# A change to a kernel

A Trainium2 kernel in raw Bass. Each change is traced through the code before it is run; then its result is given, and at the end why.

## The inputs

From the reference program:

~~~python
D_MODEL = 1024
BATCH = 1
SEQ = 256
DEPTH = 2
HEAD_DIM = 64
LRU_WIDTH = D_MODEL // 2
LRU_BLOCKS = LRU_WIDTH // HEAD_DIM
SB_HEADS = D_MODEL // 256
FOX_HEADS = D_MODEL // 256
SB_WIDTH = SB_HEADS * HEAD_DIM
FOX_WIDTH = FOX_HEADS * HEAD_DIM
D_MIX = LRU_WIDTH + SB_WIDTH + FOX_WIDTH
CONV_WIDTH = 4
LRU_C = 8.0
D_FF = 2816
Q_BLOCK = 128
N_SUB = 3
EPS = 1e-6
SPLIT_SIZES = (LRU_WIDTH, LRU_WIDTH,
               SB_WIDTH, SB_WIDTH, SB_WIDTH,
               FOX_WIDTH, FOX_WIDTH, FOX_WIDTH,
               FOX_HEADS)
N_IN = sum(SPLIT_SIZES)
SPLIT_POINTS = tuple(int(v) for v in np.cumsum(SPLIT_SIZES)[:-1])
CHUNK = 64
NEG_INF = -1e30
N_MIXERS = 4
GROUP_W = D_MODEL // N_MIXERS
D_MIX_2 = N_MIXERS * GROUP_W
POOL_WINDOWS = (2, 4, 8, 16)
N_POOL_GROUPS = len(POOL_WINDOWS)
POOL_GROUP = GROUP_W // N_POOL_GROUPS
CA_HEADS = GROUP_W // HEAD_DIM
CA_LEFT_CHUNKS = 8
CA_MAX_REL = 256
CA_REL_SIZE = CHUNK + CA_MAX_REL
SA_HEADS = GROUP_W // HEAD_DIM
def setup_inputs(seed=0):
    out = dict(first_inputs(seed))
    for name, value in second_inputs(seed + 1).items():
        if name != "x":
            out[name + "_2"] = value
    return out
def setup_inputs(seed=0):
    import zlib
    import numpy as np
    out = dict(_drawn_inputs(seed))
    spreads = {}
    factors = {'b_rgate': 8.0,
     'b_igate': 8.0,
     'g_mix_2': 3.311,
     'pool_scale_2': 4.66,
     'ca_rel_2': 2.877,
     'mla_g_cq_2': 8.0,
     'mla_g_ckv_2': 7.61,
     'g_group_2': 4.321,
     'g_ffn_2': 4.576}
    for name, (base, spread) in spreads.items():
        noise = np.random.default_rng([zlib.crc32(name.encode()), seed]).standard_normal(out[name].shape)
        drawn = base * np.exp(spread * noise) if base else spread * noise
        out[name] = jnp.asarray(drawn.astype(out[name].dtype))
    for name, factor in factors.items():
        out[name] = (out[name] * factor).astype(out[name].dtype)
    return out
~~~

## The kernel

This version passes the check below. Parts that the changes do not touch are left out, as marked.

~~~python
from contextlib import ExitStack
import numpy as np
import concourse.bass as bass
from concourse import mybir
F32 = mybir.dt.float32
F32R = mybir.dt.float32r
ALU = mybir.AluOpType
ACT = mybir.ActivationFunctionType
AX = mybir.AxisListType
D = 1024
S = 256
KD = 8
NF = 22
EPS = 1e-6
# ... lines 15 to 22 left out
def columns(spec):
    at, out = 0, {}
    for name, n in spec:
        out[name] = at
        at += n
# ... lines 28 to 34 stand in the diff
for _l in range(2):
    VEC_SPEC += [(f"bada{_l}", 72), (f"gnorm{_l}", 24), (f"convw{_l}", 16), (f"convb{_l}", 4), (f"br{_l}", 4),
                 (f"bi{_l}", 4), (f"gmix{_l}", 8), (f"gqk{_l}", 2), (f"bf{_l}", 1),
                 (f"bmod{_l}", 48), (f"g2mix{_l}", 8), (f"gcq{_l}", 2), (f"gckv{_l}", 1),
                 (f"ggroup{_l}", 8), (f"gffn{_l}", 8), (f"wf{_l}", 32)]
VEC, NVEC = columns(VEC_SPEC)
SUBS = [("ffn", 0, 0), ("mix1", 0, 1), ("ffn", 0, 2), ("ffn", 1, 0), ("mix1", 1, 1), ("ffn", 1, 2),
        ("mix2", 0, 0), ("ffn", 0, 1), ("mix2", 1, 0), ("ffn", 1, 1)]
NSUB = len(SUBS)
# ... lines 44 to 47 left out
FFN_AT = {n: j for j, n in enumerate(n for n in range(NSUB) if SUBS[n][0] == "ffn")}
# ... lines 49 to 58 left out
def ada_halves(n, t):
    halves = range(2 * ADA_N[n])
    ticks = NF - 3 if n == NSUB - 1 else NTICK["ffn"] - 3
    return [half_panel(n, q) for q in halves if 3 + q * ticks // len(halves) == t]
def build(nc, A):
    ctx = ExitStack()
    with ctx:
# ... lines 66 to 69 left out
        PS = ctx.enter_context(nc.psum_tensor("PS", [128, 8, 512], F32))
# ... lines 71 to 79 left out
        SQ = sb("SQ", [128, KD, S])
# ... lines 81 to 84 left out
        VC = sb("VC", [128, NVEC])
        MOD = sb("MOD", [128, 240])
        AB = sb("AB", [128, 88])
        SM_ = sb("SMALL", [128, 188])
# ... lines 89 to 101 left out
        s_astep, s_dstep = sem("s_astep"), sem("s_dstep")
        s_xr, s_xg, s_xgl, s_fss, s_frs, s_fa, s_fd = (sem("s_" + k) for k in ("xr", "xg", "xgl", "fss", "frs", "fa", "fd"))
        s_cc, s_shift, s_row, s_flip = (sem("s_" + k) for k in ("cc", "shift", "row", "flip"))
        s_xt, s_x0, s_sq, s_ss, s_r = sem("s_xt"), sem("s_x0"), sem("s_sq"), sem("s_ss"), sem("s_r")
        s_xn, s_hh, s_hl = sem("s_xn"), sem("s_hh"), sem("s_hl")
        s_ab, s_yh, s_yl, s_psum, s_free, s_early = (sem("s_" + k) for k in ("ab", "yh", "yl", "psum", "free", "early"))
# ... lines 108 to 113 left out
        s_asc, s_amx, s_aex = sem("s_asc"), sem("s_amx"), sem("s_aex")
        s_atr, s_apt, s_apv = sem("s_atr"), sem("s_apt"), sem("s_apv")
# ... lines 116 to 130 left out
        def const(name, n=None, rows=128):
            n = n or dict(CONST_SPEC)[name]
            return CN[0:rows, CONST[name]:CONST[name] + n]
        def vec(name, i=0, n=1):
            return VC[:, VEC[name] + i:VEC[name] + i + n]
        ident, ones, bd, ntri, partner, rev, causal, nones = (const(n) for n in (
            "ident", "ones", "bd", "ntri", "partner", "rev", "causal", "nones"))
        eps = const("eps")
        ident1 = identr[:, :].bitcast(F32)
        one = const("one")
# ... lines 141 to 254 left out
        stat = [SM_[:, 32 + 16 * i:48 + 16 * i] for i in range(4)]
        spl = SM_[:, 96:112]
        rs0, rs1 = SM_[:, 0:2], SM_[:, 2:4]
# ... lines 258 to 310 left out
        def _(e):
# ... lines 312 to 317 left out
            for p, (kind, i, j) in enumerate(loads):
# ... lines 319 to 332 left out
                if kind == "ada":
                    name, k = ada_source(i)
                    e.dma_start(ring[:, p % NSLOT, :], A[name][k][:, D * j:D * j + D]).then_inc(s_slot[p % NSLOT], 16)
# ... lines 336 to 350 left out
        def _(e):
# ... lines 352 to 357 left out
            for buf in (FQ, FK, LX[:, :, 0:3]):
                e.memset(buf, 0.0).then_inc(s_zero1, 1)
            e.wait_ge(s_zero1, 2)
# ... lines 361 to 367 stand in the diff
                    e.tensor_tensor(SQ[:, c, :], SQ[:, c - 1, :], SQ[:, c, :], ALU.add).then_inc(s_psum, 1)
            def softplus():
                z, x, s_, q_, p_ = SM_[:, 128:136], SM_[:, 136:144], SM_[:, 164:172], SM_[:, 172:180], SM_[:, 180:188]
                count = 0
                def step(ins):
                    nonlocal count
                    count += 1
                    ins.then_inc(s_pstep, 1)
                    e.wait_ge(s_pstep, count)
                def ts(out, a, c1, c2, op0, op1=None):
                    return e.tensor_scalar(out, a, c1, c2, op0) if op1 is None else e.tensor_scalar(out, a, c1, c2, op0, op1)
# ... lines 379 to 382 left out
                step(ts(p_, q_, 1.0 / 15, 1.0 / 13, ALU.mult, ALU.add))
                for m in (11, 9, 7, 5, 3, 1):
                    step(e.tensor_tensor(p_, p_, q_, ALU.mult))
                    step(ts(p_, p_, 1.0 / m, None, ALU.add))
                step(e.tensor_tensor(p_, p_, s_, ALU.mult))
                step(ts(p_, p_, 2.0, None, ALU.mult))
                step(e.tensor_tensor(p_, p_, z, ALU.add))
                for l in range(2):
                    ts(spl[:, 8 * l:8 * l + 4], p_[:, 4 * l:4 * l + 4], 8.0, None, ALU.mult)
                    ts(spl[:, 8 * l + 4:8 * l + 8], p_[:, 4 * l:4 * l + 4], -8.0, None, ALU.mult)
                    last = ts(SM_[:, 156 + l:157 + l], vec(f"gqk{l}"), 0.125, None, ALU.mult)
# ... lines 394 to 400 left out
                def step(ins):
                    nonlocal count
                    count += 1
                    ins.then_inc(s_pwide, 1)
                    e.wait_ge(s_pwide, count)
# ... lines 406 to 426 left out
            for n, (kind, l, _) in enumerate(SUBS):
# ... lines 428 to 444 left out
                if n == 5:
                    e.wait_ge(s_zero2, 8)
# ... lines 447 to 454 stand in the diff
                return e.matmul(out, lhsT, rhs, start=start, stop=stop, skip_group_check=skip)
            def narrow(out, moving):
# ... lines 457 to 486 left out
            def sum_squares(m):
                e.wait_ge(s_psum, 7 * m)
                if m > 1:
                    e.wait_ge(s_r, m - 1)
                mm(PS[:, 6, 0:256], ones, SQ[:, KD - 1, :]).then_inc(s_ss, 1)
# ... lines 492 to 592 left out
            def turned_back(c):
                e.wait_ge(*((s_xg, c + 1) if c < KD - 1 else (s_xgl, 1)))
                for t in range(2):
                    last = e.transpose(PS[:, (6 if c < 4 else 0) + t, 128 * (c % 4):128 * (c % 4) + 128], XG[:, c, 128 * t:128 * t + 128], ident1)
# ... lines 597 to 607 stand in the diff
                for i in range(KD * kt):
                    c, k, g = i // kt, i % kt, i % 8
                    h = h0 + i // 8
# ... lines 611 to 624 left out
                        last.then_inc(s_half, 1)
                    elif k == kt - 1:
                        last.then_inc(s_op, 1)
# ... lines 628 to 638 stand in the diff
                for f in range(NF):
                    if f >= 5:
                        e.wait_ge(s_glu, NF * j + f - 4)
# ... lines 642 to 648 left out
            def mixer1(n):
                l = SUBS[n][1]
                a0, r0, p0, o0 = ATT0[n], TR0[n], PROJ0[n], OUT0[n]
# ... lines 652 to 687 left out
                def fox_turn(t):
                    e.wait_ge(s_aex, a0 + t + 1)
                    for kt in range(t + 1):
                        r = t + kt
                        if r == 2:
                            e.wait_ge(s_apt, r0 + 1)
# ... lines 694 to 696 left out
                def fox_values():
                    e.wait_ge(s_apt, r0 + 3)
                    e.wait_ge(s_proj, p0 + 9)
                    e.wait_ge(s_gnr, l + 1)
                    for t in range(2):
# ... lines 702 to 705 left out
                        last.then_inc(s_apv, 1)
                def stick_scores(p):
# ... lines 708 to 711 left out
                    for j in range(2):
                        rows = slice(64 * j, 64 * j + 64)
                        mm(PS[:, 2 + 2 * p + j, 256:384], SBK[rows, p, 128:256], SBQ[rows, p, 128:256],
                           start=False, stop=False, skip=True).then_inc(s_z, 1)
# ... lines 716 to 734 left out
                def recurrence_sums():
                    e.wait_ge(s_apt, r0 + 2)
# ... lines 737 to 777 left out
            def mixer2(n):
                l = SUBS[n][1]
                h0 = 2 * UNIT0[n]
                a0, r0, p0, o0 = ATT0[n], TR0[n], PROJ0[n], OUT0[n]
# ... lines 782 to 827 left out
                def latent_sums():
                    e.wait_ge(s_msq, l + 1)
                    for t in range(2):
                        for k in range(2):
                            mm(PS[:, 6, 256 + t:257 + t], MSQ[:, k, 128 * t:128 * t + 128], one, start=k == 0, stop=k == 1)
                    mm(PS[:, 6, 0:256], ones, MSQ[:, 2, :]).then_inc(s_mss, 1)
# ... lines 834 to 841 left out
                        last = mm(PS[:, 7, 256 * j:256 * j + 256], CKV[:, 128 * j:128 * j + 128], wv)
                    last.then_inc(s_mv, 1)
                def scores_free(a):
# ... lines 845 to 853 stand in the diff
                    for kt in range(t + 1):
                        last = mm(s4[:, h // 2, h % 2, 128 * kt:128 * kt + 128],
                                  table[kt][:, h, 128 * (t - kt):128 * (t - kt) + 128], rev, start=False, stop=kt == t, skip=True)
                    return last
                def sa_score(a, t):
                    m = 128 * (t + 1)
                    scores_free(a)
                    e.wait_ge(s_sel, 2 * l + t + 1)
                    s4 = score_pair(2, t)
                    for j in range(2):
                        mm(s4[:, :, j, :], identr[:, :], WKR[t][:, :].rearrange("p (o k) -> p o k", o=1).to_broadcast([128, 2, m]),
                           start=True, stop=False, skip=True)
                    for h in range(4):
                        rows = slice(64 * (h % 2), 64 * (h % 2) + 64)
                        mm(s4[:, h // 2, h % 2, :], SAQ[rows, h // 2, 128 * t:128 * t + 128], SAK[rows, 0:m], start=False, stop=False, skip=True)
# ... lines 869 to 871 left out
                def ca_score(a, t):
                    scores_free(a)
                    s4 = score_pair(2, t)
                    for h in range(4):
                        rows = slice(64 * (h % 2), 64 * (h % 2) + 64)
                        mm(s4[:, h // 2, h % 2, :], CAQ[rows, h // 2, 128 * t:128 * t + 128], CAK[rows, h // 2, 0:128 * (t + 1)],
                           start=h < 2, stop=False, skip=True)
                    for h in range(4):
                        last = toe(s4, t, h, TCA)
                    last.then_inc(s_asc, 1)
                def turn(a, t, r):
                    e.wait_ge(s_aex, a + 1)
                    for kt in range(t + 1):
                        if r + kt >= r0 + 2:
                            e.wait_ge(s_apt, r + kt - 1)
                        for h in range(4):
# ... lines 888 to 902 stand in the diff
                    e.wait_ge(s_pmixg, l + 1)
                    e.wait_ge(s_o, o)
                    for j in range(2):
# ... lines 906 to 911 left out
                def of_sa(kt, h):
# ... lines 913 to 935 left out
                def beside_caq():
                    mla_score(a0 + 1, 1)
                    e.wait_ge(s_relu, 6 * (l + 1))
                    turn(a0, 0, r0)
                def beside_cav():
                    turn(a0 + 1, 1, r0 + 1)
# ... lines 942 to 944 left out
                def beside_cak():
# ... lines 946 to 948 left out
                    attend(a0 + 2, 0, r0 + 4, o0 + 4, of_sa)
                    turned_out(n, o0 + 2)
                columns(n, 7, 1, 6, beside_caq)
                attend(a0, 0, r0 + 1, o0, of_mla)
                tokens(n, 8, 0, 7, beside_cav)
                attend(a0 + 1, 1, r0 + 3, o0 + 2, of_mla)
                turned_out(n, o0)
                turn(a0 + 2, 0, r0 + 3)
                columns(n, 9, 1, 8, beside_cak)
                turned_out(n, o0 + 3)
                turn(a0 + 3, 1, r0 + 4)
# ... lines 960 to 966 stand in the diff
                    5: (lambda: turned_out(n, o0 + 6),),
                    6: (lambda: turned_out(n, o0 + 7),),
# ... lines 969 to 972 left out
            for k in range(KD):
                last = e.transpose(PS[:, k // 4, 128 * (k % 4):128 * (k % 4) + 128], vec("c", k).to_broadcast([128, 128]), ident)
            last.then_inc(s_cspread, 1)
            e.wait_ge(s_xload, 16)
            def turned_in(rows, c, b):
                for t in range(2):
                    q = 256 * (c % 2) + 128 * t
                    last = e.transpose(PS[:, b, q:q + 128], rows[:, t, 128 * c:128 * c + 128], ident)
# ... lines 981 to 1013 left out
        def _(e):
            count = {"step": 0, "half": 0}
            def step(ins):
                count["step"] += 1
                ins.then_inc(s_astep, 1)
                e.wait_ge(s_astep, count["step"])
            def lnexp():
                e.preload_act_table_set(LNEXP)
            def hi_half(i):
# ... lines 1023 to 1029 left out
                e.activation(half_of(i)[0], slot_of(("half", i, 0))[:, 0:w], ACT.Copy).then_inc(s_hi, 1)
# ... lines 1031 to 1033 left out
            def gained(m, c):
# ... lines 1035 to 1039 left out
                e.activation(HH[:, c, 0:S], X[:, c, :], ACT.Copy, scale=AB[:, 8 * m + c:8 * m + c + 1]).then_inc(s_yh, 1)
            def square(m, c):
                e.activation(SQ[:, c, :], X[:, c, :], ACT.Square).then_inc(s_sq, 1)
            def norm(m):
# ... lines 1044 to 1046 left out
                e.activation(R[:, :], R[:, :], ACT.Exp, scale=-0.5).then_inc(s_r, 1)
# ... lines 1048 to 1056 left out
            def renewed(n, c):
# ... lines 1058 to 1068 left out
                if n + 1 == NSUB and c < KD - 1:
                    e.activation(XG[:, c, :], X[:, c, :], ACT.Copy, scale=vec("gfinal", c)).then_inc(s_xg, 1)
# ... lines 1071 to 1076 left out
            def ffn(n):
                j = FFN_AT[n]
                def rounded(f):
                    e.wait_ge(s_glu, NF * j + f + 1)
                    e.activation(AH[:, f, :], G6[:, 3 + f % 3, :], ACT.Copy).then_inc(s_ah, 1)
# ... lines 1082 to 1090 left out
                for f in range(2 if n > 0 else 0, NF):
# ... lines 1092 to 1099 left out
                    if n == 0 and f == 16:
                        e.wait_ge(s_const_rest, 16)
                        for exact, k in ((identr, "ident"), (causalr, "causal"), (sbposr, "sbpos")):
                            e.activation(exact[:, :], const(k), ACT.Copy).then_inc(s_exact, 1)
# ... lines 1104 to 1119 left out
            def tile_scale(n, o):
                ss, rs = SM_[:, 112 + o % 2:113 + o % 2], SM_[:, 114 + o % 2:115 + o % 2]
                e.wait_ge(s_o, o + 1)
                step(e.activation(JK, OT[o % 4], ACT.Square, accum_out=ss))
                step(e.activation(ss, ss, ACT.Ln, bias=eps, scale=1.0 / 256))
                e.activation(rs, ss, ACT.Exp, scale=-0.5).then_inc(s_oss, 1)
            def tile_out(n, o):
                at, t = OTILES[SUBS[n][0]][o - OUT0[n]]
                e.wait_ge(s_ot, o + 1)
                for c in range(2):
                    last = e.activation(YH[:, at + c, 128 * t:128 * t + 128], PS[:, turn_bank(n, o), 256 + 128 * c:384 + 128 * c], ACT.Copy,
                                        scale=vec(gains_of(n), at + c))
                last.then_inc(s_oh, 1)
            def mixer1(n):
                l = SUBS[n][1]
                u0, h0 = UNIT0[n], 2 * UNIT0[n]
                a0, r0, p0, o0 = ATT0[n], TR0[n], PROJ0[n], OUT0[n]
                def projected(u, out, b, scale=1.0):
                    e.wait_ge(s_half, h0 + 2 * u + 2)
                    e.activation(out, pair(b), ACT.Copy, scale=scale).then_inc(s_proj, 1)
                def gate_out(i):
                    e.wait_ge(s_gate, 4 * l + i + 1)
                    for g in range(2):
                        bias = VEC[f"br{l}"] + 4 * g + i
                        last = e.activation(G[:, i, g, :], PS[:, 2 + i, 256 * g:256 * g + 256], ACT.Sigmoid,
                                            bias=VC[:, bias:bias + 1], scale=1.0)
                    last.then_inc(s_sig, 1)
                def stick_logs(p):
# ... lines 1148 to 1151 left out
                    e.activation(l_, l_, ACT.Ln, bias=one, scale=1.0).then_inc(s_zl, 1)
                def stick_weights(p):
                    e.wait_ge(s_cum, 2 * l + p + 1)
                    e.activation(SBL[p], PS[:, 2 + 2 * p:4 + 2 * p, 0:384], ACT.Exp).then_inc(s_ze, 1)
                def exponents(t):
                    p3, s3, st = softmax_of(t), score_bank(n, (2, 4)[t], t), stat[t]
# ... lines 1158 to 1162 left out
                def by_keys(r):
                    e.wait_ge(s_atr, r0 + r + 1)
                    e.activation(PT[:, r, :], PS[:, 6 + r % 2, :], ACT.Copy).then_inc(s_apt, 1)
# ... lines 1166 to 1199 left out
                e.activation(F1, F1, ACT.Ln, bias=one[0:4, :], scale=1.0).then_inc(s_fln, 1)
# ... lines 1201 to 1207 left out
                e.activation(TT, TT, ACT.Exp, scale=0.5).then_inc(s_mult, 1)
                e.wait_ge(s_fxss, l + 1)
                for b in range(2):
                    half = sq[:, 2 * b:2 * b + 2, :]
                    step(e.activation(half, pair(6 + b), ACT.Ln, bias=eps, scale=1.0 / 64))
                    e.activation(half, half, ACT.Exp, scale=-0.5).then_inc(s_fxr, 1)
# ... lines 1214 to 1217 left out
                e.activation(SBK, pair(1), ACT.Copy).then_inc(s_proj, 1)
# ... lines 1219 to 1229 left out
                e.activation(GT[:, 0, :], GT[:, 0, :], ACT.Exp, scale=-0.5).then_inc(s_gnr, 1)
                by_keys(2)
                stick_logs(1)
                for k in range(4):
                    e.wait_ge(s_gny, 4 * l + k + 1)
                    e.activation(YH[:, k, :], LG[:, k, :], ACT.Copy).then_inc(s_gnh, 1)
# ... lines 1236 to 1256 left out
            def mixer2(n):
                l = SUBS[n][1]
                u0, h0 = UNIT0[n], 2 * UNIT0[n]
                a0, r0, p0, o0 = ATT0[n], TR0[n], PROJ0[n], OUT0[n]
                def landed_in(u):
                    e.wait_ge(s_half, h0 + 2 * u + 2)
                def projected(u, out, b, scale=1.0):
                    landed_in(u)
                    e.activation(out, pair(b), ACT.Copy, scale=scale).then_inc(s_proj, 1)
# ... lines 1266 to 1276 left out
                def exponents2(a, t, scale, turns):
                    p3, s3, s4, st = softmax2_of(a, t), score_bank(n, 2, t), score_pair(2, t), stat[a % 2]
# ... lines 1279 to 1286 left out
                def by_keys(r, kt, tiles):
                    e.wait_ge(s_atr, r + 1)
                    e.wait_ge(s_apv, tiles)
                    e.activation(PT2[:, kt, :], PS[:, 4 + r % 2, :], ACT.Copy).then_inc(s_apt, 1)
# ... lines 1291 to 1303 left out
                e.activation(SAK[64:128, :], PS[0:64, 0, 0:256], ACT.Copy).then_inc(s_proj, 1)
# ... lines 1305 to 1313 left out
                e.activation(IW, v3(PS[:, 7, 0:256], 2)[:, :, 64:72], ACT.Copy, scale=float(8 ** -0.5 * 64 ** -0.5)).then_inc(s_sav, 1)
# ... lines 1315 to 1317 left out
                e.activation(CKV, PS[:, 0, 0:256], ACT.Copy).then_inc(s_proj, 1)
# ... lines 1319 to 1326 left out
                step(e.activation(MSQ[:, 3, :], PS[:, 6, 0:256], ACT.Ln, bias=eps, scale=1.0 / 128))
                e.activation(rq, rq, ACT.Exp, scale=-0.5).then_inc(s_rq, 1)
                e.activation(MSQ[:, 3, :], MSQ[:, 3, :], ACT.Exp, scale=-0.5).then_inc(s_mr, 1)
# ... lines 1330 to 1333 left out
                e.activation(MV, pair(7), ACT.Copy).then_inc(s_mkv, 1)
                projected(6, PU[:, :, 16:272], 0)
                exponents2(a0, 0, rq[:, 0:1], r0)
                hi(u0 + 8)
                by_keys(r0, 0, a0)
                exponents2(a0 + 1, 1, rq[:, 1:2], r0)
                projected(7, CAQ, 1, 0.125)
                hi(u0 + 9)
                tile_scale(n, o0)
                by_keys(r0 + 1, 0, a0 + 1)
                by_keys(r0 + 2, 1, a0 + 1)
                tile_scale(n, o0 + 1)
                exponents2(a0 + 2, 0, 1.0, r0 + 1)
                projected(8, CAV, 0)
                hi_half(2 * u0 + 20)
                tile_out(n, o0)
                by_keys(r0 + 3, 0, a0 + 2)
                tile_scale(n, o0 + 2)
                hi_half(2 * u0 + 21)
                tile_out(n, o0 + 1)
# ... lines 1354 to 1361 stand in the diff
                by_keys(r0 + 5, 1, a0 + 3)
# ... lines 1363 to 1375 stand in the diff
                hi_half(2 * u0 + 25)
                tile_out(n, o0 + 6)
                tile_out(n, o0 + 7)
# ... lines 1379 to 1389 left out
            e.activation(CB[:, :], PS[:, 0:2, :].rearrange("p a s -> p (a s)"), ACT.Copy).then_inc(s_cb, 1)
            e.wait_ge(s_lam, 1)
            e.activation(SM_[:, 136:144], SM_[:, 128:136], ACT.Exp, scale=-1.0).then_inc(s_lame, 1)
            e.wait_ge(s_const, 16)
            e.wait_ge(s_xload, 16)
            for t in range(2):
                step(e.activation(xr_rows[:, t, :], x_rows[:, t, :], ACT.Square, accum_out=rs0[:, t:t + 1]))
            step(e.activation(rs0, rs0, ACT.Ln, bias=eps, scale=1.0 / D))
            step(e.activation(rs0, rs0, ACT.Exp, scale=-0.5))
            for t in range(2):
                e.activation(xr_rows[:, t, :], x_rows[:, t, :], ACT.Copy, scale=rs0[:, t:t + 1]).then_inc(s_xr, 1)
            def input_columns(b):
                e.wait_ge(s_xt, b + 1)
                e.activation(X[:, 2 * b:2 * b + 2, :], pair(2 + b % 2), ACT.Copy).then_inc(s_x0, 1)
            def scaled(c):
                e.wait_ge(s_xt, 4 + c // 2 + 1)
                xr = PS[:, 4 + c // 2, 256 * (c % 2):256 * (c % 2) + 256]
                e.activation(SQ[:, c, :], xr, ACT.Copy, scale=AB[:, c:c + 1]).then_inc(s_xn, 1)
            def rounded_in(c):
                e.wait_ge(s_xn, c + 1)
                e.wait_ge(s_mod, 4 + c // 2 + 1)
                e.activation(HH[:, c, 0:S], SQ[:, c, :], ACT.Identity, bias=MOD[:, c:c + 1], scale=1.0).then_inc(s_hh, 1)
# ... lines 1412 to 1419 left out
            e.activation(shift_out, PS[0:1, 0, 0:256], ACT.Copy).then_inc(s_row, 1)
# ... lines 1421 to 1425 left out
            for i in range(2):
                e.activation(WFH[:, i, :], vec(f"wf{i}", 0, 32), ACT.Copy).then_inc(s_wfa, 1)
            hi_half(1)
            for n, (kind, l, _) in enumerate(SUBS):
# ... lines 1430 to 1433 left out
                elif kind == "mix2":
                    mixer2(n)
                else:
# ... lines 1437 to 1446 stand in the diff
        @block.vector
        def _(e):
            count = {"step": 0}
            def step(ins):
                count["step"] += 1
                ins.then_inc(s_dstep, 1)
                e.wait_ge(s_dstep, count["step"])
            def ts(out, a, s1, s2, op0, op1):
                return e.tensor_scalar(out, a, s1, s2, op0) if s2 is None else e.tensor_scalar(out, a, s1, s2, op0, op1)
# ... lines 1456 to 1459 left out
            def lo_half(i):
                u = i // 2
                if u >= len(units):
                    return
                w = units[u][1]
                wh, wl = half_of(i)
                e.wait_ge(s_hi, i + 1)
                tt(wl, slot_of(("half", i, 0))[:, 0:w], wh.bitcast(F32), ALU.subtract).then_inc(s_lo, 1)
            def lo(u):
                lo_half(2 * u)
                lo_half(2 * u + 1)
            def ada_half(i, j):
# ... lines 1472 to 1474 left out
                bias = vec(f"bada{i // 36}", 2 * (i % 36) + j) if i < 72 else vec(f"bmod{(i - 72) // 24}", 2 * ((i - 72) % 24) + j)
# ... lines 1476 to 1482 left out
            def share(n, q):
# ... lines 1484 to 1488 left out
            def gains(m):
                g = vec(f"gnorm{m // 3}", 8 * (m % 3), 8) if m < 6 else vec((f"g2mix{(m - 6) // 2}", f"gffn{(m - 6) // 2}")[m % 2], 0, 8)
                e.wait_ge(s_mod, 12 * m + 8 if m > 0 else 4)
                stt(AB[:, 8 * m:8 * m + 8], MOD[:, 24 * m + 8:24 * m + 16], 1.0, g, ALU.add, ALU.mult).then_inc(s_ab, 1)
            def norm(m):
                e.wait_ge(s_r, m)
                for c in range(KD):
                    gain = AB[:, 8 * m + c:8 * m + c + 1]
                    stt(SQ[:, c, :], X[:, c, :], gain, R[:, :], ALU.mult, ALU.mult).then_inc(s_xn, 1)
# ... lines 1498 to 1526 left out
            def residual(n, c):
                e.wait_ge(*summed(n, c))
                stt(X[:, c, :], PS[:, down_bank(n, c), 0:256], MOD[:, 24 * n + 16 + c:24 * n + 17 + c], X[:, c, :], ALU.mult,
                    ALU.add).then_inc(s_x, 1)
            def down(n):
# ... lines 1532 to 1534 left out
                for t in range(first, NTICK[kind]):
                    if t > NF:
                        lo(UNIT0[n] + t + 1)
                    for c in ends_in(n, t - first):
                        residual(n, c)
                        if n == NSUB - 1 and c == KD - 1:
                            e.wait_ge(s_x, 8 * NSUB)
                            ts(XG[:, c, :], X[:, c, :], vec("gfinal", c), None, ALU.mult, None).then_inc(s_xgl, 1)
# ... lines 1543 to 1575 left out
            def unit_rows(n, o):
                e.wait_ge(s_oss, o + 1)
                ts(OT[o % 4], OT[o % 4], SM_[:, 114 + o % 2:115 + o % 2], None, ALU.mult, None).then_inc(s_od, 1)
            def tile_rest(n, o):
                at, t = OTILES[SUBS[n][0]][o - OUT0[n]]
                q = slice(128 * t, 128 * t + 128)
                e.wait_ge(s_oh, o + 1)
                for c in range(2):
                    last = stt(YL[:, at + c, q], PS[:, turn_bank(n, o), 256 + 128 * c:384 + 128 * c], vec(gains_of(n), at + c),
                               YH[:, at + c, q].bitcast(F32), ALU.mult, ALU.subtract)
                last.then_inc(s_ol, 1)
            def partial(n, c):
                e.wait_ge(*summed2(n, 0, c))
                stt(X[:, c, :], out_bank2(n, 0, c), MOD[:, 24 * n + 16 + c:24 * n + 17 + c], X[:, c, :], ALU.mult,
                    ALU.add).then_inc(s_xp, 1)
            def renewal(n):
# ... lines 1592 to 1594 left out
                for c in range(KD):
                    e.wait_ge(*summed2(n, 1, c))
                    stt(X[:, c, :], out_bank2(n, 1, c), MOD[:, 24 * n + 16 + c:24 * n + 17 + c], X[:, c, :], ALU.mult,
                        ALU.add).then_inc(s_x, 1)
# ... lines 1599 to 1607 left out
            def mixer1(n):
                l = SUBS[n][1]
                u0 = UNIT0[n]
                a0, r0, p0, o0 = ATT0[n], TR0[n], PROJ0[n], OUT0[n]
                cw, cbv = VEC[f"convw{l}"], VEC[f"convb{l}"]
                F0, F1 = FT[0:4, 0, :], FT[0:4, 1, :]
                def conv(i):
# ... lines 1615 to 1620 left out
                    stt(U[:, i, :], LX[:, i, 0:256], VC[:, cw + i:cw + i + 1], U[:, i, :], ALU.mult, ALU.add).then_inc(s_u, 1)
# ... lines 1622 to 1629 left out
                def maxima(t):
                    e.wait_ge(s_asc, a0 + t + 1)
                    e.tensor_reduce(stat[t][:, 0:4], score_bank(n, (2, 4)[t], t), AX.X, ALU.max, negate=True).then_inc(s_amx, 1)
                def fox_tile(t):
                    st = stat[t]
                    e.wait_ge(s_aex, a0 + t + 1)
                    step(e.reciprocal(st[:, 12:16], st[:, 8:12]))
                    e.wait_ge(s_apv, a0 + t + 1)
                    tt(v3(OT[t], 4), v3(PS[:, 6 + t, 0:256], 4),
                       st[:, 12:16].rearrange("p (h o) -> p h o", o=1).to_broadcast([128, 4, 64]), ALU.mult).then_inc(s_o, 1)
# ... lines 1640 to 1678 left out
                stt(TT, q, 1.0, TT, ALU.add, ALU.mult).then_inc(s_om, 1)
# ... lines 1680 to 1685 left out
                ts(FQ[96:100, :, :], every, 1.0, None, ALU.mult, None).then_inc(s_F, 1)
# ... lines 1687 to 1739 left out
            def mixer2(n):
                l = SUBS[n][1]
                u0 = UNIT0[n]
                a0, r0, p0, o0 = ATT0[n], TR0[n], PROJ0[n], OUT0[n]
# ... lines 1744 to 1764 left out
                def selected(t):
# ... lines 1766 to 1768 left out
                    ts(WKR[t][:, :], wk, BIG, -BIG, ALU.mult, ALU.add).then_inc(s_sel, 1)
                def key_turn():
# ... lines 1771 to 1776 left out
                    tt(KH[64:96, :, :], k1.rearrange("p (o s) -> p o s", o=1).to_broadcast([32, 4, 256]),
                       k2.rearrange("p (o s) -> p o s", o=1).to_broadcast([32, 4, 256]), ALU.add).then_inc(s_qkr, 1)
                def query_turn():
                    cos, sin = const("cos"), const("sin")
# ... lines 1781 to 1784 left out
                    for h in range(4):
                        a = 32 * h
                        last = tt(QH[64:96, h, :], ROT[a:a + 32, 0:256], ROT[a:a + 32, 256:512], ALU.add)
# ... lines 1788 to 1791 left out
                def maxima2(a, t, scaled=False):
                    st = stat[a % 2]
                    e.wait_ge(s_asc, a + 1)
                    if scaled:
                        ins = e.tensor_reduce(st[:, 0:4], score_bank(n, 2, t), AX.X, ALU.max, negate=True)
                    else:
                        ins = e.tensor_reduce(v3(st[:, 0:4], 2), score_pair(2, t), AX.X, ALU.max, negate=True)
                    if scaled:
                        step(ins)
                        e.wait_ge(s_rq, l + 1)
                        ins = ts(st[:, 4:8], st[:, 0:4], rq[:, t:t + 1], None, ALU.mult, None)
                    ins.then_inc(s_amx, 1)
                def tile_free(o):
                    if o >= o0 + 4:
                        e.wait_ge(s_ot, o - 3)
                def attended2(a, o):
                    st = stat[a % 2]
                    e.wait_ge(s_aex, a + 1)
                    step(e.reciprocal(st[:, 12:16], st[:, 8:12]))
                    e.wait_ge(s_apv, a + 1)
                    tile_free(o)
                    tt(v3(OT[o % 4], 4), v3(PS[:, 6, 0:256], 4),
                       st[:, 12:16].rearrange("p (h o) -> p h o", o=1).to_broadcast([128, 4, 64]), ALU.mult).then_inc(s_o, 1)
                def pooled(t, o):
                    e.wait_ge(s_poolmm, 2 * l + t + 1)
                    tile_free(o)
                    tt(OT[o % 4], PS[:, 6, 0:256], PSR, ALU.mult).then_inc(s_o, 1)
                def narrow_pools():
                    cnt = v3(const("cnt"), 2)
# ... lines 1821 to 1824 left out
                    step(tt(PW[:, 0, 1:272], PU[:, 0, 1:272], PU[:, 0, 0:271], ALU.add))
                    tt(U2[0:64, 0, :], PW[0:64, 0, 16:272], cnt[0:64, 0, :], ALU.mult)
                    step(tt(P2[:, 0, 3:272], PW[:, 0, 3:272], PW[:, 0, 1:270], ALU.add))
                    step(tt(U2[64:128, 0, :], P2[64:128, 0, 16:272], cnt[64:128, 0, :], ALU.mult))
                    tt(U2[:, 0, :], U2[:, 0, :], PU[:, 0, 16:272], ALU.subtract).then_inc(s_pmix, 1)
                ts(SM_[:, 120:122], vec(f"gcq{l}", 0, 2), float(96 ** -0.5), None, ALU.mult, None).then_inc(s_gcq, 1)
                lo(u0 + 1)
                norm(n)
                lo_half(2 * u0 + 4)
                normalised(n)
                lo_half(2 * u0 + 5)
# ... lines 1836 to 1846 left out
                lo_half(2 * u0 + 12)
                latent_norm()
                lo_half(2 * u0 + 13)
# ... lines 1850 to 1858 left out
                largest(1, (0,))
                attended2(a0, o0)
                largest(1, (1, 2, 3))
# ... lines 1862 to 1868 stand in the diff
                attended2(a0 + 1, o0 + 2)
                tile_rest(n, o0)
                largest(1, (6, 7))
# ... lines 1872 to 1903 stand in the diff
                partial(n, 4)
                tile_rest(n, o0 + 5)
                unit_rows(n, o0 + 7)
                partial(n, 5)
                lo_half(2 * u0 + 25)
                tile_rest(n, o0 + 6)
                partial(n, 6)
                tile_rest(n, o0 + 7)
                partial(n, 7)
# ... lines 1913 to 1920 left out
            step(ts(SM_[:, 164:172], SM_[:, 136:144], 2.0, None, ALU.add, None))
            ts(SM_[:, 128:136], vec("lam", 0, 8), -1.0, 0.0, ALU.mult, ALU.max)
# ... lines 1923 to 1935 left out
            tt(MOD[:, 4:6], PS[:, 1, 0:2], vec("bada0", 4, 2), ALU.add).then_inc(s_mod, 1)
# ... lines 1937 to 1939 left out
            lo_half(0)
            for k in range(4, KD):
                h_rest(0, k)
            lo_half(1)
            for n, (kind, l, _) in enumerate(SUBS):
                if n == 1:
                    e.wait_ge(s_const_rest, 16)
                if kind == "mix1":
                    mixer1(n)
                elif kind == "mix2":
# ... lines 1950 to 1955 stand in the diff
                ts(OUT[:, 1, 512 * g:512 * g + 512], PS[:, (7, 1)[g], :], rs1[:, 1:2], None, ALU.mult, None).then_inc(s_fd, 1)
def constants():
    c = np.zeros((128, NCONST), np.float32)
    def put(name, a):
        a = np.asarray(a, np.float32)
        c[0:a.shape[0], CONST[name]:CONST[name] + a.shape[1]] = a
    i = np.arange(128)
    put("ident", np.eye(128))
    put("ones", np.ones((128, 128)))
    put("bd", (i[:, None] // 64 == i[None, :] // 64))
    put("ntri", np.where(i[:, None] >= i[None, :], -1.0, 0.0))
    put("nones", -np.ones((128, 128)))
    put("rev", (i[:, None] // 64 * 64 + 63 - i[:, None] % 64 == i[None, :]))
    p = np.zeros((128, 96))
    p[96 + (np.arange(32) + 16) % 32, 64 + np.arange(32)] = 1.0
    put("partner", p)
# ... lines 1972 to 1974 left out
    put("cos", cos[:, i % 16].T)
    put("sin", (sin[:, i % 16] * np.where(i % 32 < 16, -1.0, 1.0)[None, :]).T)
# ... lines 1977 to 1979 left out
    put("cnt", cnt.reshape(2, 128, 256).transpose(1, 0, 2).reshape(128, 512))
    put("causal", np.where(i[None, :] <= i[:, None], 0.0, -BIG))
    chunk = np.zeros((128, 256))
    chunk[:, 128:] = np.where(i[None, :] // 64 <= i[:, None] // 64, 0.0, -BIG)
    put("chunk", chunk)
    put("sbpos", np.where(i[:, None] >= i[None, :], -BIG, 0.0))
# ... lines 1986 to 1991 stand in the diff
    n = np.abs(rel)
    nf = np.maximum(n, 1).astype(np.float32)
# ... lines 1994 to 2107 left out
~~~

## The check

Each version is built for the chip and then run in the instruction-level simulator with its race detector on. The run must end, and the outputs must be finite and agree with the reference within bounds. A version can fail by a data race, a semaphore race, a deadlock, NaN or inf, wrong values, a read of memory that it has not written, or a refusal by the build. The simulator fills memory that was never written with NaN and refuses most reads of bytes that still belong to an earlier tile.

## Change 1, to the kernel above

~~~diff
--- before.py
+++ after.py
@@ -28,7 +28,7 @@
     return out, at
 CONST_SPEC = [("bd", 128), ("ntri", 128), ("partner", 96), ("rev", 128), ("cos", 256), ("sin", 256),
               ("cnt", 512), ("causal", 128), ("nones", 128), ("chunk", 256), ("sbpos", 128), ("sb01", 128),
-              ("ident", 128), ("ones", 128), ("eps", 1), ("one", 1)]
+              ("ident", 128), ("ones", 128), ("eps", 1), ("one", 1), ("share", 1)]
 CONST, NCONST = columns(CONST_SPEC)
 FIRST = CONST["ident"]
 VEC_SPEC = [("gfinal", 8), ("lam", 8), ("c", 8)]
@@ -361,7 +361,7 @@
             for rows in (FQ[64:68, :, :], FK[96:100, :, :]):
                 e.dma_start(rows.rearrange("p a s -> p (a s)"), A["onehead"]).then_inc(s_fsel, 16)
             def square_sums(m):
-                for c in range(1, KD):
+                for c in range(1, KD if m < NSUB else KD - 1):
                     e.wait_ge(s_sq, 8 * m - 7 + c)
                     if c > 1:
                         e.wait_ge(s_psum, 7 * m + c - 8)
@@ -447,8 +447,7 @@
                     for i, buf in enumerate((QH, KH)):
                         e.dma_start(buf[96:99, :, :].rearrange("p a s -> p (a s)"), A["mlamask"][i]).then_inc(s_mlamask, 16)
                     toeplitz(TSA, A["t5rel"], s_toe_sa)
-                if n + 1 < NSUB:
-                    square_sums(n + 1)
+                square_sums(n + 1)
         @block.tensor
         def _(e):
             def mm(out, lhsT, rhs, start=True, stop=True, skip=False):
@@ -597,11 +596,10 @@
                 if c % 4 == 3:
                     last.then_inc(s_xt, 1)
             def token_sums(c):
-                e.wait_ge(s_sq, 8 * NSUB - 8 + c + 1)
                 for t in range(2):
-                    last = mm(PS[:, 2, t:t + 1], SQ[:, c, 128 * t:128 * t + 128], one, start=c == 0 and t == 0, stop=c == KD - 1, skip=True)
-                if c == KD - 1:
-                    last.then_inc(s_fss, 1)
+                    last = mm(PS[:, 2, t:t + 1], SQ[:, c, 128 * t:128 * t + 128], const("share"), start=c < KD - 1 and t == 0,
+                              stop=c == KD - 1, skip=True)
+                return last
             def out_proj(n, xh, xl, ready):
                 kt = depth_of(n)
                 h0 = down_half(n)
@@ -628,11 +626,12 @@
                     if n == NSUB - 1 and k == kt - 1:
                         if c >= 2:
                             turned_back(c - 2)
-                            token_sums(c - 2)
                 if n == NSUB - 1:
+                    e.wait_ge(s_psum, 7 * NSUB - 1)
+                    token_sums(6)
                     turned_back(6)
-                    token_sums(6)
-                    token_sums(7)
+                    e.wait_ge(s_sq, 8 * NSUB)
+                    token_sums(7).then_inc(s_fss, 1)
                     turned_back(7)
             def ffn(n):
                 j = FFN_AT[n]
@@ -845,9 +844,10 @@
                     if a > a0:
                         e.wait_ge(s_aex, a)
                 def mla_score(a, t):
-                    scores_free(a)
                     s3 = score_bank(n, 2, t)
-                    for h in range(4):
+                    for h in (0, 1, 2, 3) if t == 0 else (2, 3, 0, 1):
+                        if h == 0:
+                            scores_free(a)
                         last = mm(s3[:, h, :], QH[:, h, 128 * t:128 * t + 128], KH[:, h, 0:128 * (t + 1)])
                     last.then_inc(s_asc, 1)
                 def toe(s4, t, h, table):
@@ -888,15 +888,16 @@
                             last = e.transpose(PS[:, 4 + (r + kt) % 2, 128 * h:128 * h + 128],
                                                softmax2_of(a, t)[:, h, 128 * kt:128 * kt + 128], ident1)
                         last.then_inc(s_atr, 1)
-                def attend(a, t, r, o, of):
+                def attend(a, t, r, o, of, heads=range(4)):
                     e.wait_ge(s_apt, r)
                     if o > o0:
                         e.wait_ge(s_o, o)
-                    for h in range(4):
+                    for h in heads:
                         for kt in range(t + 1):
                             last = mm(PS[:, 6, 64 * h:64 * h + 64], PT2[:, kt, 128 * h:128 * h + 128], of(kt, h),
                                       start=kt == 0, stop=kt == t)
-                    last.then_inc(s_apv, 1)
+                    if 3 in heads:
+                        last.then_inc(s_apv, 1)
                 def pooled(t, o):
                     e.wait_ge(s_poolw, 32 * (l + 1))
                     e.wait_ge(s_pmix, l + 1)
@@ -960,7 +961,8 @@
                 e.wait_ge(s_proj, p0 + 9)
                 out_round(n, 0, {
                     0: (lambda: e.wait_ge(s_toe_ca, 64 * (l + 1)), lambda: e.wait_ge(s_proj, p0 + 10), lambda: ca_score(a0 + 4, 0)),
-                    1: (lambda: attend(a0 + 3, 1, r0 + 6, o0 + 5, of_sa), lambda: ca_score(a0 + 5, 1), lambda: turn(a0 + 4, 0, r0 + 6)),
+                    1: (lambda: attend(a0 + 3, 1, r0 + 6, o0 + 5, of_sa, (0, 1)), lambda: ca_score(a0 + 5, 1),
+                        lambda: attend(a0 + 3, 1, r0 + 6, o0 + 5, of_sa, (2, 3)), lambda: turn(a0 + 4, 0, r0 + 6)),
                     2: (lambda: attend(a0 + 4, 0, r0 + 7, o0 + 6, of_ca), lambda: turned_out(n, o0 + 4), lambda: turn(a0 + 5, 1, r0 + 7)),
                     3: (lambda: attend(a0 + 5, 1, r0 + 9, o0 + 7, of_ca),),
                     4: (lambda: turned_out(n, o0 + 5),),
@@ -1354,8 +1356,8 @@
                 tile_scale(n, o0 + 3)
                 tile_out(n, o0 + 2)
                 exponents2(a0 + 3, 1, 1.0, r0 + 3)
+                tile_out(n, o0 + 3)
                 tile_scale(n, o0 + 4)
-                tile_out(n, o0 + 3)
                 e.wait_ge(s_wsum, 2 * l + 2)
                 projected(9, CAK, 1)
                 by_keys(r0 + 4, 0, a0 + 3)
@@ -1363,13 +1365,13 @@
                 hi_half(2 * u0 + 22)
                 exponents2(a0 + 4, 0, 1.0, r0 + 4)
                 hi_half(2 * u0 + 23)
-                tile_scale(n, o0 + 5)
                 by_keys(r0 + 6, 0, a0 + 4)
                 exponents2(a0 + 5, 1, 1.0, r0 + 6)
-                tile_scale(n, o0 + 6)
+                tile_scale(n, o0 + 5)
                 tile_out(n, o0 + 4)
                 by_keys(r0 + 7, 0, a0 + 5)
                 by_keys(r0 + 8, 1, a0 + 5)
+                tile_scale(n, o0 + 6)
                 hi_half(2 * u0 + 24)
                 tile_scale(n, o0 + 7)
                 tile_out(n, o0 + 5)
@@ -1437,10 +1439,7 @@
                     ffn(n)
                 if n + 1 < NSUB:
                     norm(n + 1)
-            e.wait_ge(s_fss, 1)
-            step(e.activation(rs1, PS[:, 2, 0:2], ACT.Ln, bias=eps, scale=1.0 / D))
-            step(e.activation(rs1, rs1, ACT.Exp, scale=-0.5))
-            e.activation(rs0, rs1, ACT.Copy).then_inc(s_frs, 1)
+            e.wait_ge(s_frs, 1)
             for g in range(2):
                 e.wait_ge(s_xt, 8 + g + 1)
                 e.activation(OUT[:, 0, 512 * g:512 * g + 512], PS[:, (6, 0)[g], :], ACT.Copy, scale=rs1[:, 0:1]).then_inc(s_fa, 1)
@@ -1862,7 +1861,6 @@
                 pooled(0, o0 + 1)
                 lo_half(2 * u0 + 18)
                 maxima2(a0 + 2, 0)
-                lo_half(2 * u0 + 19)
                 unit_rows(n, o0)
                 unit_rows(n, o0 + 1)
                 largest(1, (4, 5))
@@ -1872,32 +1870,33 @@
                 selected(1)
                 pooled(1, o0 + 3)
                 unit_rows(n, o0 + 2)
-                lo_half(2 * u0 + 20)
+                lo_half(2 * u0 + 19)
                 tile_rest(n, o0 + 1)
                 unit_rows(n, o0 + 3)
+                lo_half(2 * u0 + 20)
                 maxima2(a0 + 3, 1)
                 attended2(a0 + 2, o0 + 4)
                 tile_rest(n, o0 + 2)
                 lo_half(2 * u0 + 21)
+                tile_rest(n, o0 + 3)
                 unit_rows(n, o0 + 4)
                 gates(n)
                 share(n, 0)
-                tile_rest(n, o0 + 3)
                 lo_half(2 * u0 + 22)
                 maxima2(a0 + 4, 0)
                 partial(n, 0)
                 share(n, 1)
                 lo_half(2 * u0 + 23)
-                attended2(a0 + 3, o0 + 5)
                 partial(n, 1)
                 maxima2(a0 + 5, 1)
-                unit_rows(n, o0 + 5)
+                attended2(a0 + 3, o0 + 5)
                 attended2(a0 + 4, o0 + 6)
                 partial(n, 2)
+                unit_rows(n, o0 + 5)
+                tile_rest(n, o0 + 4)
                 share(n, 2)
-                tile_rest(n, o0 + 4)
+                partial(n, 3)
                 unit_rows(n, o0 + 6)
-                partial(n, 3)
                 share(n, 3)
                 attended2(a0 + 5, o0 + 7)
                 lo_half(2 * u0 + 24)
@@ -1950,6 +1949,8 @@
                     mixer2(n)
                 else:
                     ffn(n)
+            e.wait_ge(s_fss, 1)
+            ts(rs1, PS[:, 2, 0:2], EPS, -0.5, ALU.add, ALU.mult).then_inc(s_frs, 1)
             e.wait_ge(s_frs, 1)
             for g in range(2):
                 e.wait_ge(s_xt, 8 + g + 1)
@@ -1986,6 +1987,7 @@
     put("sb01", (i[:, None] < i[None, :]))
     put("eps", np.full((128, 1), EPS))
     put("one", np.ones((128, 1)))
+    put("share", np.full((128, 1), 1.0 / D))
     return c
 def buckets():
     rel = -(np.arange(320) - 63)
~~~

### Trace

1. The hunks, in order.
- `CONST_SPEC` gains `("share", 1)`, and `constants()` fills it with 1/D.
- `square_sums` stops at `KD - 1` for `m == NSUB`, and its `n + 1 < NSUB` guard goes (SQ, s_sq, s_psum).
- `token_sums` loses its wait, takes "share", and runs only for c = 6 and 7 (bank 2, s_fss).
- `mla_score` reorders its heads and moves `scores_free`.
- `attend` gains a `heads` argument. Tick 1 splits `attend(a0 + 3)` around `ca_score(a0 + 5)` (bank 6, s_apv).
- ScalarE moves `tile_out(o0+3)`, `tile_scale(o0+5)` and `tile_scale(o0+6)`.
- The final rs1 computation moves from ScalarE to VectorE (s_frs).
- VectorE moves several `lo_half`, `tile_rest`, `unit_rows`, `partial`, `maxima2` and `attended2` calls.

2. Who writes "share" before its read? `columns` places it after "one", so `FIRST` is unchanged and NCONST grows by one column, 4 bytes a partition. `put("share", np.full((128, 1), 1.0 / D))` supplies the values. The loading DMA is not printed, but its neighbour "one" sits in the same tail. The read, at the kernel's end, comes long after the const waits.

3. Prefix sums for m = 10. `square_sums(10)` runs c = 1..6. At c = 1 it waits s_sq >= 74, so two squares of the tenth set exist. At c = 2 it waits s_psum >= 64; nine earlier sets gave 63, so the first add of this set is done. At c = 6 it waits s_sq >= 79 and s_psum >= 68, and its own increment makes 69. PE waits `7 * NSUB - 1` = 69, so SQ[:, 6] holds the sum of squares 0 to 6. SQ[:, 7] needs s_sq >= 80, which is `8 * NSUB`. The counts agree.

4. Does the accumulation in bank 2 hold? For c = 6, t = 0, `start` is true and clears the bank's bits. At t = 1 `start` is false, and column 1 has a clear bit, so the matmul overwrites. For c = 7 both columns have set bits and accumulate. That is the disjoint-column idiom which the Trainium skill's "PSUM — Partial Sum Buffer" gives. The result is the complete sum of squares over 1024 features times 1/1024, a mean square. `turned_back(6)` between them writes other banks (0 and 1), so it does not clear these bits.

5. Head order in `mla_score`. At t = 0 four heads of 128 columns fill one bank. At t = 1 heads of 256 columns cover two banks, and heads 2 and 3 are expected in the second, which a0's scores do not occupy. `scores_free` still precedes heads 0 and 1. The body of `score_bank` and the earlier users of that second bank are left out, so this closes only as far as the printed widths go.

6. Can the split attend deadlock? Tick 1 runs heads 0 and 1, then `ca_score(a0 + 5)`, which waits s_aex >= a0+5. That needs `exponents2(a0 + 4)`, whose scores came in tick 0 and whose maximum comes from `maxima2(a0 + 4, 0)`. On ScalarE it stands before `by_keys(r0 + 6, 0, a0 + 4)`, which is the call needing s_apv >= a0+4. So heads 2 and 3 need not have finished first. On VectorE `tile_rest(n, o0 + 3)`, moved ahead, precedes that maximum as before; its s_oh comes from `tile_out(n, o0 + 3)`, moved ahead on ScalarE too. The only s_apv increment comes with heads 2 and 3, because of `if 3 in heads`. No cycle in the printed calls.

7. `lo_half(2 * u0 + 19)` now follows `pooled(1, o0 + 3)`. Does PE need that half before it issues the pooling matmuls? The body of `columns` and the first lines of `beside_cak` are left out, so the call point of the side work is unseen. No printed line makes a cycle.

8. Statistics slots. `maxima2(a0 + 5, 1)` now precedes `attended2(a0 + 3, o0 + 5)`, and both use `stat[a % 2]`, the same slot. The maximum writes columns 0:4 and the reciprocal reads 8:12, so those two do not overlap. Could `exponents2(a0 + 5)` refill 8:12 before `e.reciprocal(st[:, 12:16], st[:, 8:12])` reads them? Formerly `tile_scale(n, o0 + 5)`, waiting s_o >= o0+6, stood ahead of it on ScalarE; now it stands behind. The waits and the accumulator operands of `exponents2` are in left-out lines, so a hazard is possible but not established.

9. OT reuse. `attended2(a0 + 3, o0 + 5)` writes OT[(o0+5) % 4], the slot of o0+1, after `tile_free` waits s_ot >= o0+2. `tile_scale(o0+6)` and `tile_scale(o0+7)` alternate SMALL columns with o % 2; o0+5 and o0+7 share them. `unit_rows(o0+5)` precedes `attended2(a0+5, o0+7)` on VectorE, and `tile_scale(o0+7)` waits for the s_o of the latter, so that reuse is behind the earlier read.

10. The final scale. The removed ScalarE code computed Ln of (sum/D + eps), then Exp with `scale=-0.5`: the reciprocal square root. The new line is `ts(rs1, PS[:, 2, 0:2], EPS, -0.5, ALU.add, ALU.mult)`. VectorE's `ts` passes both scalars and both operations to `e.tensor_scalar`. One PSUM tensor input with immediates is legal there, and s_fss orders the read. But what does it compute? With a mean square v the result is -0.5 * (v + 1e-6). For v = 1 it gives about -0.5 where 1 is needed; for v = 4, about -2 where 0.5 is needed. The sign is negative for every v >= 0.

11. Does anything downstream undo that? ScalarE waits s_frs and scales OUT[:, 0] by `rs1[:, 0:1]`; VectorE waits s_frs and scales OUT[:, 1] by `rs1[:, 1:2]`. `turned_back` transposes XG, which carries only X times gfinal. No later line takes a root, a reciprocal or a sign change. Every output element therefore has the opposite sign and a wrong magnitude, while staying finite.

12. Weighing. The missing square root is certain on every schedule and reaches all of OUT. The slot hazard of step 8 would be met earlier, yet it rests on unseen lines. The unseen bank and panel orders of steps 5 and 7 show no failure in print. The run should end with finite numbers that disagree with the reference.

Verdict before the run: it gives wrong values (chance of passing: 2 in 100).

### Result

The version failed with a data race.

~~~text
RaceCondition: Single-core race (core 0)
WRITE(SMALL) without proper synchronization with prior op READ(SMALL) which is DVE instruction #1302, but this WRITE is only synchronized with DVE instructions through #1301.
Prior Instruction I-22670 : DVE Reciprocal wait:S[s_aex]>=8 out=[dt.float32@SMALL_set+60:[[188, 128], [1, 4]]] in=[dt.float32@SMALL_set+56:[[188, 128], [1, 4]]]  update:S[s_dstep]++1
Current Instruction I-19236 : ACT Activation wait:S[s_atr]>=12 out=[dt.float32@SCR_set+5120:[[22248, 128], [1, 256]], dt.float32@SMALL_set+56:[[188, 128], [1, 1]]] in=[dt.float32@PS_set+1024:[[4096, 128], [1, 256]], dt.float32@SMALL_set+48:[[188, 128], [1, 1]], 1, 0] func=ActivationFunctionType.Exp 
~~~

## Trying a fix

Step 8 holds: DVE #1302 is the reciprocal of `attended2(a0 + 3, o0 + 5)`, with a0 = 4 (S[s_aex]>=8). The write at SMALL+56 is `exponents2(a0 + 5)`, S[s_atr]>=12. A repair can order them; waiting on s_o keeps VectorE's new order. Step 10's missing root also needs mending.

~~~diff
--- before.py
+++ after.py
@@ -1367,4 +1367,5 @@
                 hi_half(2 * u0 + 23)
                 by_keys(r0 + 6, 0, a0 + 4)
+                e.wait_ge(s_o, o0 + 6)
                 exponents2(a0 + 5, 1, 1.0, r0 + 6)
                 tile_scale(n, o0 + 5)
@@ -1951,5 +1952,5 @@
                     ffn(n)
             e.wait_ge(s_fss, 1)
-            ts(rs1, PS[:, 2, 0:2], EPS, -0.5, ALU.add, ALU.mult).then_inc(s_frs, 1)
+            ts(rs1, PS[:, 2, 0:2], EPS, -0.5, ALU.add, ALU.pow).then_inc(s_frs, 1)
             e.wait_ge(s_frs, 1)
             for g in range(2):
~~~

The sixth `s_o` increment of the block follows the reciprocal, so the count o0 + 6 covers its read. It needs `s_apv` at a0 + 4, which `by_keys(r0 + 6, 0, a0 + 4)` already awaited, so no cycle appears. The second edit raises the mean square plus EPS to the power -0.5. The risks are the unprinted power operation, which the build may refuse, and a hidden bank hazard among the moved calls; both look smaller than the case for passing. Chance of passing: 83 in 100.

The patched version was refused by the build.

~~~text
DOES NOT COMPILE: (TensorScalarPtr: I-23775)Source Kernel "kernel:"File "kernel.py",line 1455 [INTERNAL_ERROR] [NCC_IXCG864] ISA check failed
 6# 0x000055CE233FD59B in bin/walrus_driver
[cut]
~~~

### A second try, on top of the first

The first try's cause stands, but its patch fell short: the build refuses it with NCC_IXCG864, an ISA check, on TensorScalarPtr I-23775 at line 1455. That line is likely the `ts` helper. The number comes after I-22670, which is consistent with the last VectorE code, and the only VectorE instruction that the try altered is the `rs1` line with the power operation. So that operation is the likely reason; the text ends at `[cut]`. Change 1 set it off by moving a reciprocal root to an engine whose printed operations give none. A repair has to supply (v + EPS) to the power -0.5, v being the mean square already divided by D through "share". The removed ScalarE pair, Ln with bias and Exp with `scale=-0.5`, gives it; Ln now takes scale 1.0. The new `wait_ge(s_o, o0 + 6)` stays.

~~~diff
--- before.py
+++ after.py
@@ -1441,4 +1441,7 @@
                 if n + 1 < NSUB:
                     norm(n + 1)
+            e.wait_ge(s_fss, 1)
+            step(e.activation(rs1, PS[:, 2, 0:2], ACT.Ln, bias=eps, scale=1.0))
+            e.activation(rs1, rs1, ACT.Exp, scale=-0.5).then_inc(s_frs, 1)
             e.wait_ge(s_frs, 1)
             for g in range(2):
@@ -1951,6 +1954,4 @@
                 else:
                     ffn(n)
-            e.wait_ge(s_fss, 1)
-            ts(rs1, PS[:, 2, 0:2], EPS, -0.5, ALU.add, ALU.pow).then_inc(s_frs, 1)
             e.wait_ge(s_frs, 1)
             for g in range(2):
~~~

`s_fss` orders ScalarE's read of bank 2 after the last sum, `step` orders Exp after Ln, and the single `s_frs` increment releases both engines' scaling of OUT. Nothing is divided by D twice, because Ln takes scale 1.0. The pair is the one that passed before the change, so a refusal is unlikely. What remains is a hazard among the other moved calls that the stopped runs may not have reached, which weighs little. Chance of passing: 88 in 100.

The patched version passed the check.

The run confirms that the race is gone and that the outputs agree with the reference; the patched version was not run on a chip. The patch cures both faults. It gives up the overlap of the Exp with the whole of `attended2(a0 + 3, o0 + 5)`, multiply included, and the move of `rs1` to VectorE. Calling `attended2` before `maxima2(a0 + 5, 1)` would order them too; that was not run. The second try calls its pair the one that passed before the change, but the Ln of that pair had `scale=1.0 / D`.

## Why change 1 failed

The deciding rule, from the message, is that a write needs synchronization past the prior read. Before change 1 two things ordered these accesses: `attended2(a0 + 3, o0 + 5)` stood ahead of `maxima2(a0 + 5, 1)` on VectorE, and `tile_scale(n, o0 + 5)`, with its wait for `s_o`, ahead of the Exp on ScalarE.

The Trainium skill's big-picture page calls unsynced concurrent access a real hazard, so a chip is exposed too: the reciprocal could read new sums, though whether the Exp wins there is not run.

The second fault's rule is arithmetic: a norm's scale has to be the reciprocal root of the mean square plus EPS. A multiply by -0.5 is not that power.

The trace in hindsight. Step 8 found the right pair and the right columns, then dropped them: "a hazard is possible but not established". It left open what the left-out lines might order.

The printed calls could decide more. `exponents2` takes `stat[a % 2]`, and the reciprocal waits `s_aex` before reading 8:12, which points to ScalarE as the writer of the sums. The semaphores that lead to the Exp, `s_asc`, `s_amx` and, by the message, `s_atr`, are all raised without the reciprocal of a0+3. The `by_keys(r0 + 6, 0, a0 + 4)` ahead of it waits for `turn(a0 + 4, 0, r0 + 6)` and `attend(a0 + 3)`, and neither needs that reciprocal. Apart from `s_dstep`, which the printed code awaits only on VectorE, the first printed signal after the reciprocal is the `s_o` increment, whose ScalarE wait the change moved behind the Exp.

Step 12 then ranked this below the missing root, and its forecast of a failure by wrong values was false: the check reported the race. Steps 10 and 11 hold by arithmetic, but that fault comes later and no run showed its effect. The patched version has `ACT.Ln` and `ACT.Exp` back in its place.

To carry over. When a change moves calls on engines that reuse a buffer, list for each refill the last read of the old contents. Check that some wait at or ahead of the refill leads back, directly or through other engines, to a signal raised after that read, and not only to signals of instructions now issued before it.
